# A change to a kernel

A Trainium2 kernel in Tile. Each change is traced through the code before it is run; then its result is given, and at the end why.

## The inputs

From the reference program:

~~~python
D_MODEL = 1024
BATCH = 1
SEQ = 2048
DEPTH = 1
GRID_W = 64
F32 = jnp.float32
EPS = 1e-6
HY_WIDTH = D_MODEL // 4
NA_HEAD_DIM = 64
NA_WIDTH = D_MODEL // 2
NA_HEADS = NA_WIDTH // NA_HEAD_DIM
POOL_WIDTH = D_MODEL // 4
POOL_WINDOWS = (2, 4, 8, 16)
POOL_GROUPS = len(POOL_WINDOWS)
POOL_GROUP_DIM = POOL_WIDTH // POOL_GROUPS
IN_WIDTH = 3 * HY_WIDTH + 3 * NA_WIDTH + POOL_WIDTH
SHORT_CONV = 3
FILTER_EMB = 33
FILTER_BANDS = (FILTER_EMB - 1) // 2
FILTER_HIDDEN = 64
DECAY_FAST = 0.3
DECAY_SLOW = 1.5
DECAY_TARGET = 1e-2
NA_KH_MAX = 8
NA_KW = 16
N_EXPERTS = 16
EC_CAPACITY = 2
EXPERT_FF = 2 * D_MODEL
kernel_name = 'hybrid_hyena_natten_pool_ecmoe_encoder'
_drawn_inputs = setup_inputs
def setup_inputs(seed: int = 0) -> dict:
    key = jax.random.key(seed)
    ks = jax.random.split(key, 24)
    n = lambda k, s, sc: jax.random.normal(k, s, F32) * sc
    gain = lambda k, s: 1.0 + 0.02 * jax.random.normal(k, s, F32)
    L_ = DEPTH
    return {
        'x': jax.random.normal(ks[0], (BATCH, SEQ, D_MODEL), F32),
        'norm1_g': gain(ks[1], (L_, D_MODEL)),
        'w_in': n(ks[2], (L_, D_MODEL, IN_WIDTH), D_MODEL ** -0.5),
        'hy_short_w': n(ks[3], (L_, SHORT_CONV, 3 * HY_WIDTH), SHORT_CONV ** -0.5),
        'hy_short_b': n(ks[4], (L_, 3 * HY_WIDTH), 0.02),
        'hy_f_w1': n(ks[5], (L_, FILTER_EMB, FILTER_HIDDEN), FILTER_EMB ** -0.5),
        'hy_f_b1': n(ks[6], (L_, FILTER_HIDDEN), 0.02),
        'hy_f_w2': n(ks[7], (L_, FILTER_HIDDEN, FILTER_HIDDEN), FILTER_HIDDEN ** -0.5),
        'hy_f_b2': n(ks[8], (L_, FILTER_HIDDEN), 0.02),
        'hy_f_wout': n(ks[9], (L_, FILTER_HIDDEN, 2 * HY_WIDTH), FILTER_HIDDEN ** -0.5),
        'hy_f_freq': gain(ks[10], (L_, FILTER_HIDDEN)),
        'hy_skip': n(ks[11], (L_, HY_WIDTH), 1.0),
        'na_rpb': n(ks[12], (L_, NA_HEADS, 2 * NA_KH_MAX - 1, 2 * NA_KW - 1), 0.02),
        'pool_w': n(ks[13], (L_, POOL_GROUPS, POOL_GROUP_DIM, POOL_GROUP_DIM), POOL_GROUP_DIM ** -0.5),
        'pool_scale': 1.0 + 0.1 * jax.random.normal(ks[14], (L_, POOL_WIDTH), F32),
        'mix_norm_g': gain(ks[15], (L_, D_MODEL)),
        'w_out': n(ks[16], (L_, D_MODEL, D_MODEL), D_MODEL ** -0.5),
        'norm2_g': gain(ks[17], (L_, D_MODEL)),
        'w_router': n(ks[18], (L_, D_MODEL, N_EXPERTS), D_MODEL ** -0.5),
        'w_gate': n(ks[19], (L_, N_EXPERTS, D_MODEL, EXPERT_FF), D_MODEL ** -0.5),
        'w_up': n(ks[20], (L_, N_EXPERTS, D_MODEL, EXPERT_FF), D_MODEL ** -0.5),
        'w_down': n(ks[21], (L_, N_EXPERTS, EXPERT_FF, D_MODEL), EXPERT_FF ** -0.5),
        'final_g': gain(ks[22], (D_MODEL,)),
    }
def setup_inputs(seed=0):
    import zlib
    import numpy as np
    out = dict(_drawn_inputs(seed))
    spreads = {}
    factors = {'hy_short_b': 3.504,
     'hy_f_b1': 3.81,
     'hy_f_b2': 3.735,
     'hy_f_freq': 4.953,
     'na_rpb': 4.748,
     'mix_norm_g': 3.292,
     'norm2_g': 4.972,
     'final_g': 2.827}
    for name, (base, spread) in spreads.items():
        noise = np.random.default_rng([zlib.crc32(name.encode()), seed]).standard_normal(out[name].shape)
        drawn = base * np.exp(spread * noise) if base else spread * noise
        out[name] = __import__('jax').numpy.asarray(drawn.astype(out[name].dtype))
    for name, factor in factors.items():
        out[name] = (out[name] * factor).astype(out[name].dtype)
    return out
~~~

## The kernel

This version passes the check below. Parts that the changes do not touch are left out, as marked.

~~~python
import contextlib
import itertools
import math
import numpy as np
import concourse.bass as bass
import concourse.tile as tile
from concourse import mybir
F = mybir.dt.float32
R = mybir.dt.float32r
BF = mybir.dt.bfloat16
I32 = mybir.dt.int32
U32 = mybir.dt.uint32
AF = mybir.ActivationFunctionType
OP = mybir.AluOpType
AX = mybir.AxisListType
PSUM = bass.MemoryType.PSUM
DRAM = bass.MemoryType.DRAM
L = 2048
D = 1024
EPS = 1e-6
NE = 16
CAP = 256
FF = 2048
BIG = 1.0e30
DIGITS = (4, 4, 4, 3)
MAGIC = 12582912.0
TWO_PI_BELOW = 6.283185
F1, F2, H1, HZ, HY = 0,0,0,0,0
def _parts(m):
    m = np.ascontiguousarray(m).astype(np.float32)
    h = ((m.view(np.uint32) + np.uint32(0x800)) & np.uint32(0xFFFFF000)).view(np.float32)
    return h, m - h
def _consts():
    c = {}
    c["ident"] = np.eye(128, dtype=np.float32)
    n1 = np.arange(128)
    n2 = np.arange(16)
    n = 16 * n1[:, None] + n2[None, :]
    j = np.arange(64)
    fwd = np.zeros((128, 16, 2, 64, 2))
    inv = np.zeros((64, 2, 16, 2, 128))
    for a in range(2):
        k1 = 2 * j + a
        th = 2.0 * np.pi * ((n[:, :, None] * k1[None, None, :]) % 4096) / 4096.0
        fwd[:, :, a, :, 0] = np.cos(th)
        fwd[:, :, a, :, 1] = -np.sin(th)
        tt = np.transpose(th, (2, 1, 0))
        inv[:, 0, :, a, :] = np.cos(tt) * (2.0 / 4096.0)
        inv[:, 1, :, a, :] = -np.sin(tt) * (2.0 / 4096.0)
    alt = 1.0 - 2.0 * (n1 % 2)
    fwd[:, :, 0, 0, 1] = alt[:, None]
    inv[0, 1, :, 0, :] = alt[None, :] * (2.0 / 4096.0)
    c["dft_f"] = np.stack(_parts(fwd.reshape(128, 16, 2, 128)), axis=2)
    c["dft_g"] = np.ascontiguousarray(fwd.reshape(128, 16, 2, 128)).astype(np.float32)
    c["dft_i"] = np.ascontiguousarray(inv.reshape(128, 16, 2, 128)).astype(np.float32)
    k2 = np.arange(16)
    ph = 2.0 * np.pi * ((n2[:, None] * k2[None, :]) % 16) / 16.0
    cs, sn = np.cos(ph), np.sin(ph)
    ph32 = 2.0 * np.pi * ((n2[:, None] * (1 + 2 * k2[None, :])) % 32) / 32.0
    c32, s32 = np.cos(ph32), np.sin(ph32)
    z = np.zeros((4, 2, 16, 2, 4, 16))
    iv = np.zeros((2, 4, 16, 4, 2, 16))
    for s in range(4):
        z[s, 0, :, 0, s, :] = cs
        z[s, 1, :, 0, s, :] = sn
        z[s, 0, :, 1, s, :] = -sn
        z[s, 1, :, 1, s, :] = cs
        iv[0, s, :, s, 0, :] = cs.T
        iv[1, s, :, s, 0, :] = -sn.T
        iv[0, s, :, s, 1, :] = sn.T
        iv[1, s, :, s, 1, :] = cs.T
    z0, iv0 = z.copy(), iv.copy()
    z0[0] = 0.0
# ... lines 74 to 108 left out
    edge = np.zeros((128, 2, 16), f32)
    for g, w in enumerate((2, 4, 8, 16)):
        rows = slice((g % 2) * 64, (g % 2) * 64 + 64)
        wr[rows, g // 2] = 1.0 / w
        for q in range(16):
            tt = q if q < 8 else L - 16 + q
            cnt = min(L, tt + w // 2) - max(0, tt - w // 2)
            edge[rows, g // 2, q] = f32(1.0) / f32(cnt)
    c["pool_e"] = np.concatenate([wr, edge.reshape(128, 32)], axis=1)
    p = np.arange(128)
    c["same_e"] = (p[:, None] % 16 == p[None, :] % 16).astype(f32)
    c["prev_e"] = ((p[:, None] % 16 == p[None, :] % 16) & (p[:, None] // 16 < p[None, :] // 16)).astype(f32)
    jt = np.array([[q * 4.0 ** (n - 1 - k) * 2.0 ** (-9 * ph) for q in range(4)]
                   for ph, n in enumerate(DIGITS) for k in range(n)], f32)
    c["search"] = np.tile(jt.reshape(1, -1), (128, 1))
    c["iota"] = np.tile(np.arange(256, dtype=f32)[None], (128, 1))
# ... lines 125 to 129 left out
def _layouts(a):
    f = np.zeros((128, 451), np.float32)
    f[0:33, 0:64] = a["hy_f_w1"][0]
    for h in range(2):
        r = slice(h * 64, h * 64 + 64)
        f[r, 64 + h * 64:128 + h * 64] = a["hy_f_w2"][0]
        f[r, 192:448] = a["hy_f_wout"][0][:, h * 256:h * 256 + 256]
        for q, n in enumerate(("hy_f_b1", "hy_f_b2", "hy_f_freq")):
            f[r, 448 + q] = a[n][0]
    g = np.zeros((128, 258), np.float32)
# ... lines 140 to 148 left out
    return {"par_f": f, "par_p": g, "par_h": h, "rpb_r": np.ascontiguousarray(rpb).reshape(120, 31)}
def _bc(ap, n, rows=128):
    return bass.AP(tensor=ap.tensor, offset=ap.offset, ap=[[0, rows], [1, n]])
class Trunk:
    def __init__(self, tc, i, o, c):
        self.tc, self.nc, self.i, self.o, self.c = tc, tc.nc, i, o, c
        self.n = 0
    def name(self, s):
        self.n += 1
        return f"{s}_{self.n}"
    def sb(self, pool, shape, tag, dt=F, bufs=None):
        kw = {} if bufs is None else {"bufs": bufs}
        return pool.tile(list(shape), dt, tag=tag, name=self.name(tag), **kw)
    def bank(self, tag, shape=(128, 512)):
        pool, bufs = self.psb[tag]
        return pool.tile(list(shape), F, tag=tag, name=self.name(tag), bufs=bufs)
    def rms(self, pool, ss, n, w):
        a = self.sb(pool, [128, w], f"rms_a{w}", bufs=2)
        self.nc.gpsimd.tensor_scalar(a, ss, 1.0 / n, EPS, op0=OP.mult, op1=OP.add)
        r = self.sb(pool, [128, w], f"rms_r{w}", bufs=2)
        self.nc.gpsimd.tensor_tensor(r, a, self.mhalf[:, 0:w], op=OP.pow)
        self.mark = self.nc.cur_bb.bb.instructions[-1]
        return r
    def split(self, hi, lo, src):
        self.nc.scalar.activation(hi, src, AF.Copy)
        self.nc.vector.tensor_tensor(lo, src, hi.bitcast(F), op=OP.subtract)
    def mm3(self, out, lh, ll, rh, rl, start, stop):
        mm = self.nc.tensor.matmul
        mm(out, lhsT=lh, rhs=rh, start=start, stop=False)
        mm(out, lhsT=lh, rhs=rl, start=False, stop=False)
        mm(out, lhsT=ll, rhs=rh, start=False, stop=stop)
    def prep(self, pool, early, chunk, out):
        nc = self.nc
        x = self.i["x"].rearrange("b s d -> (b s) d")
        th = self.sb(pool, [128, 8, 512], "hT_h", R, bufs=2)
        tl = self.sb(pool, [128, 8, 512], "hT_l", R, bufs=2)
        out[chunk] = th, tl
        for t in range(4):
            xt = self.sb(early, [128, D], "x0", bufs=4)
            nc.sync.dma_start(xt, x[(chunk * 4 + t) * 128:(chunk * 4 + t + 1) * 128])
            if chunk + t == 0:
                nc.sync.dma_start(self.g1, _bc(self.i["norm1_g"], D))
            sq = self.sb(pool, [128, D], "e2", BF, bufs=4)
            ss = self.sb(pool, [128, 1], "ss1", bufs=3)
            nc.scalar.activation(sq, xt, AF.Square, accum_out=ss)
            rs = self.rms(pool, ss, D, 1)
            nc.vector.scalar_tensor_tensor(xt, xt, rs, self.g1, op0=OP.mult, op1=OP.mult)
            for q in range(2):
                pt = self.bank("tp")
                for d in range(4):
                    dd = q * 4 + d
                    nc.tensor.transpose(pt[:, d * 128:(d + 1) * 128], xt[:, dd * 128:(dd + 1) * 128], self.ident)
                pv = pt.rearrange("p (d t) -> p d t", d=4)
                self.split(th[:, q * 4:q * 4 + 4, t * 128:(t + 1) * 128],
                           tl[:, q * 4:q * 4 + 4, t * 128:(t + 1) * 128], pv)
            yield
    def proj(self, pool, early):
        nc, i = self.nc, self.i
        w_in = i["w_in"][0].rearrange("(c p) n -> p c n", p=128)
        self.g1 = self.sb(early, [128, D], "g1", bufs=1)
        ht = {}
        for _ in self.prep(pool, early, 0, ht):
            pass
        groups = ((1, 2), (0, 9), (7, 8), (5, 6), (3, 4))
        for half, group in itertools.product(range(2), groups):
            if 3 in group:
                rows = slice(half * 16, half * 16 + 16)
                for k, (c0, k0, nk) in enumerate(self.CB):
                    nc.gpsimd.dma_start(self.Vc[k][rows], self.Vd.rearrange("(r c) n -> r c n", c=64)[rows, k0:k0 + nk])
            w = {}
            for s in group:
                wh, wl = [], []
                for q in range(2):
                    raw = self.sb(pool, [128, 4, 256], "w1_r", bufs=2)
                    nc.sync.dma_start(raw, w_in[:, q * 4:q * 4 + 4, s * 256:(s + 1) * 256])
                    h = self.sb(pool, [128, 4, 256], "w1_h", R, bufs=4)
                    l = self.sb(pool, [128, 4, 256], "w1_l", R, bufs=4)
                    self.split(h, l, raw)
                    wh += [h[:, d] for d in range(4)]
                    wl += [l[:, d] for d in range(4)]
                w[s] = wh, wl
            for ch in range(2):
                chunk = half * 2 + ch
                ahead = None
                if group == groups[-1] and chunk == 1 or group == groups[0] and ch == 0:
                    ahead = self.prep(pool, early, chunk + 1, ht)
                for s, m in itertools.product(group, range(2)):
                    if ahead:
                        next(ahead)
                    self.slab(pool, s, m, chunk, *w[s], *ht[chunk])
                    yield half, s
    def slab(self, pool, s, m, chunk, wh, wl, hh, hl):
        nc = self.nc
        pt = self.bank("mm")
        if s in (7, 8):
            for t2 in range(2):
                sl = slice((m * 2 + t2) * 128, (m * 2 + t2 + 1) * 128)
                for d in range(8):
                    self.mm3(pt[:, t2 * 256:(t2 + 1) * 256], hh[:, d, sl], hl[:, d, sl],
                             wh[d], wl[d], d == 0, d == 7)
            ev = self.sb(pool, [128, 2, 256], "e2", bufs=4)
            nc.scalar.activation(ev, pt.rearrange("p (a b) -> p a b", a=2), AF.Copy)
            t0 = (chunk * 4 + m * 2) * 128
            dst = self.Vd[t0:t0 + 256, (s - 7) * 256:(s - 6) * 256]
            nc.scalar.dma_start(dst.rearrange("(a p) n -> p a n", p=128), ev)
            return
        for d in range(8):
            self.mm3(pt, wh[d][:, m * 128:(m + 1) * 128], wl[d][:, m * 128:(m + 1) * 128],
                     hh[:, d, :], hl[:, d, :], d == 0, d == 7)
        tok = slice(chunk * 512, chunk * 512 + 512)
        if s in (3, 4):
            qh = self.sb(pool, [128, 4, 8, 16], "e2", R, bufs=4)
            ql = self.sb(pool, [128, 4, 8, 16], "e2", R, bufs=4)
            pv = pt.rearrange("p (r b c) -> p b r c", r=8, b=4)
            nc.scalar.activation(qh[:, 0:2], pv[:, 0:4:3], AF.Copy, scale=-0.125)
            nc.scalar.activation(qh[:, 2:4], pv[:, 1:3], AF.Copy, scale=-0.125)
            for k, b in enumerate(self.QB):
                nc.vector.scalar_tensor_tensor(ql[:, k], pv[:, b], -0.125, qh[:, k].bitcast(F),
                                               op0=OP.mult, op1=OP.subtract)
            r0 = (s - 3) * 256 + m * 128
            for eng, dst, src in ((nc.scalar, self.QHd, qh), (nc.gpsimd, self.QLd, ql)):
                eng.dma_start(dst[r0:r0 + 128, tok].bitcast(F), src.rearrange("p b r c -> p (b r c)").bitcast(F))
        elif s in (5, 6):
            kh = self.sb(pool, [128, 512], "e2", R, bufs=4)
            kl = self.sb(pool, [128, 512], "e2", R, bufs=4)
            self.split(kh, kl, pt)
            r0 = (s - 5) * 256 + m * 128
            nc.scalar.dma_start(self.KHd[r0:r0 + 128, tok].bitcast(F), kh.bitcast(F))
            nc.gpsimd.dma_start(self.KLd[r0:r0 + 128, tok].bitcast(F), kl.bitcast(F))
        else:
            ev = self.sb(pool, [128, 512], "e2", bufs=4)
            nc.scalar.activation(ev, pt, AF.Copy)
            r0 = (s if s < 3 else 3) * 256 + m * 128
            nc.scalar.dma_start(self.Ud[r0:r0 + 128, tok], ev)
    def filt(self, pool):
        nc, i, c = self.nc, self.i, self.c
        sb = lambda shape, tag, dt=F, bufs=1: self.sb(pool, shape, tag, dt, bufs)
        t2 = lambda shape=(128, 512), dt=F: sb(shape, "t2", dt, 8)
        t4 = lambda shape, dt=F: sb(shape, "t4", dt, 5)
        pf = sb([128, 451], "f_par")
        nc.gpsimd.dma_start(pf, c["par_f"])
        if HZ + HY + F2 < 3:
            nc.gpsimd.dma_start(self.d3, c["dft_3"])
        if HZ + HY + F2 > 0:
            nc.gpsimd.dma_start(self.d2.bitcast(F), c["dft_2"])
        w1, w2, wo = pf[0:33, 0:64], pf[:, 64:192], pf[:, 192:448]
# ... lines 295 to 297 left out
        def sine(out, src, b):
            u, k, r = t2(), t2(), t2()
            nc.vector.tensor_scalar(u, src, par[:, b:b + 1], par[:, 3:4], op0=OP.add, op1=OP.mult)
            nc.vector.tensor_scalar(k, u, MAGIC, None, op0=OP.add)
            nc.vector.scalar_tensor_tensor(r, k, MAGIC, u, op0=OP.subtract, op1=OP.subtract, reverse1=True)
            nc.scalar.activation(out, r, AF.Sin, scale=TWO_PI_BELOW)
        hid = sb([128, L], "f_hid")
        for b in range(4):
            fe = t4([33, 2, 512])
            nc.gpsimd.dma_start(fe, c["feat"][:, :, b * 512:(b + 1) * 512])
            p1 = self.bank("fl")
# ... lines 309 to 317 left out
        for q in range(8):
            n0 = 2 * q
            dec = t4([128, 2, 2, 256])
            nc.gpsimd.dma_start(dec, c["decay"][:, n0:n0 + 2])
            if F1:
                fm = sb([128, 2, 2, 2, 128], "f_dft", R, 2)
                nc.gpsimd.dma_start(fm.bitcast(F), c["dft_f"][:, n0:n0 + 2])
# ... lines 325 to 329 left out
                pf = self.bank("fl", (128, 2, 256))
                for e in range(2):
                    nc.tensor.matmul(pf[:, e, :], lhsT=hv[h * 64:h * 64 + 64, n0 + e, :], rhs=wo[h * 64:h * 64 + 64, :],
                                     start=True, stop=True)
                f = t2((128, 2, 256))
                nc.vector.tensor_tensor(f, pf, dec[:, :, h, :], op=OP.mult)
                fb.append(f)
            for a in range(2):
                eo, eh = t2((128, 2, 256), R), t2((128, 2, 256), R) if F1 else None
                nc.gpsimd.tensor_tensor(eo.bitcast(F), fb[0], fb[1], op=OP.subtract if a else OP.add)
                if F1:
                    self.split(eh, eo, eo.bitcast(F))
                pa = self.bank("tp", (128, 2, 256))
                for e in range(2):
                    if F1:
                        self.mm3(pa[:, e, :], fm[:, e, 0, a, :], fm[:, e, 1, a, :], eh[:, e, :], eo[:, e, :], True, True)
                    else:
                        nc.tensor.matmul(pa[:, e, :], lhsT=fm[:, e, a, :], rhs=eo[:, e, :].bitcast(F), start=True, stop=True)
                self.to_groups(t2((128, 2, 256)), self.Fd, a, n0, pa)
            yield
        for g4 in range(8):
            at, ah = t4([128, 4, 256], R), t4([128, 4, 256], R) if F2 else None
            nc.gpsimd.dma_start(at.bitcast(F), self.Fd[g4 * 4:g4 * 4 + 4].rearrange("g p n -> p g n"))
            if F2:
                self.split(ah, at, at.bitcast(F))
            ht = t4([128, 4, 256])
            for g2 in range(2):
                ph = self.bank("fl", (128, 2, 256))
                for e in range(2):
                    k, x = g2 * 2 + e, 0 if g4 + g2 + e else 2
                    if F2:
                        self.mm3(ph[:, e, :], self.d2[:, 0, x], self.d2[:, 1, x], ah[:, k, :], at[:, k, :], True, True)
                    else:
                        nc.tensor.matmul(ph[:, e, :], lhsT=self.d3[:, x], rhs=at[:, k, :].bitcast(F), start=True, stop=True)
                nc.scalar.activation(ht[:, g2 * 2:g2 * 2 + 2, :], ph, AF.Copy)
            nc.scalar.dma_start(self.Hd[g4 * 4:g4 * 4 + 4].rearrange("g p n -> p g n"), ht)
            yield
    def to_groups(self, ev, dst, a, n0, pa):
        self.nc.scalar.activation(ev, pa, AF.Copy)
        v = dst.rearrange("(a g) (r n) c -> a (g r) n c", a=2, n=16)
        self.nc.scalar.dma_start(v[a, :, n0:n0 + 2, :], ev)
    def hyena(self, pool):
        nc, i, c = self.nc, self.i, self.c
        sb = lambda shape, tag, dt=F, bufs=1: self.sb(pool, shape, tag, dt, bufs)
        t2 = lambda dt=F: sb([128, 2, 256], "t2", dt, 8)
        t4 = lambda shape, dt=F: sb(shape, "t4", dt, 5)
        ph = sb([128, 26], "hy_par")
        nc.gpsimd.dma_start(ph, c["par_h"])
        sw = ph[:, 0:18].rearrange("p (t k) -> p t k", k=3)
        sbias, skip = ph[:, 18:24], ph[:, 24:26]
        N = 1024
        def conv(t, y, part):
            u = t4([128, N + 2])
            a = part * N
            lo, hi = max(a - 1, 0), min(a + N + 1, L)
            if part == 0:
                nc.gpsimd.memset(u[:, 0:1], 0.0)
            else:
                nc.gpsimd.memset(u[:, N + 1:N + 2], 0.0)
            nc.gpsimd.dma_start(u[:, lo - a + 1:hi - a + 1], self.Ud[t * 128:(t + 1) * 128, lo:hi])
            nc.scalar.activation(y, u[:, 1:N + 1], AF.Identity, scale=sw[:, t, 1:2], bias=sbias[:, t:t + 1])
            nc.vector.scalar_tensor_tensor(y, u[:, 0:N], sw[:, t, 0:1], y, op0=OP.mult, op1=OP.add)
            nc.vector.scalar_tensor_tensor(y, u[:, 2:N + 2], sw[:, t, 2:3], y, op0=OP.mult, op1=OP.add)
        zs = [sb([128, L], f"hy_z{h}") for h in range(2)]
        for h in range(2):
            z = zs[h]
            for part in range(2):
                zp = z[:, part * N:part * N + N]
                x1 = t4([128, N])
                conv(2 + h, x1, part)
                conv(4 + h, zp, part)
                nc.gpsimd.tensor_tensor(zp, zp, x1, op=OP.mult)
                yield
        for q in range(8):
            n0 = 2 * q
            if H1:
                fm = sb([128, 2, 2, 2, 128], "f_dft", R, 2)
                nc.gpsimd.dma_start(fm.bitcast(F), c["dft_f"][:, n0:n0 + 2])
            else:
                fm = sb([128, 2, 2, 128], "f_dft", F, 2)
                nc.gpsimd.dma_start(fm, c["dft_g"][:, n0:n0 + 2])
            pt = self.bank("tp", (128, 2, 2, 128))
            for e in range(2):
                for h in range(2):
                    nc.tensor.transpose(pt[:, e, h, :], zs[h].rearrange("p (a b) -> p b a", b=16)[:, n0 + e, :], self.ident)
            if H1:
                zh, zl = t2(R), t2(R)
                self.split(zh, zl, pt.rearrange("p e h c -> p e (h c)"))
            else:
                zh = t2()
                nc.scalar.activation(zh, pt.rearrange("p e h c -> p e (h c)"), AF.Copy)
            for a in range(2):
                pa = self.bank("tp", (128, 2, 256))
                for e in range(2):
                    if H1:
                        self.mm3(pa[:, e, :], fm[:, e, 0, a, :], fm[:, e, 1, a, :], zh[:, e, :], zl[:, e, :], True, True)
                    else:
# ... lines 427 to 429 left out
        for g4 in range(8):
            gr = slice(g4 * 4, g4 * 4 + 4)
            at, ah = t4([128, 4, 256], R), t4([128, 4, 256], R) if HZ else None
            nc.gpsimd.dma_start(at.bitcast(F), self.Zd[gr].rearrange("g p n -> p g n"))
            if HZ:
                self.split(ah, at, at.bitcast(F))
            h1 = t4([128, 4, 256])
            h2 = t4([128, 4, 256])
            src = self.Hd[gr].rearrange("g p n -> p g n")
            nc.sync.dma_start(h1[0:64], src[0:64])
# ... lines 440 to 451 left out
            for g2 in range(2):
                gs = slice(g2 * 2, g2 * 2 + 2)
                first = [g4 * 4 + g2 * 2 + e == 0 for e in range(2)]
                pz = self.bank("fl", (128, 2, 256))
                for e in range(2):
                    k, x = g2 * 2 + e, 2 if first[e] else 0
                    if HZ:
                        self.mm3(pz[:, e, :], self.d2[:, 0, x], self.d2[:, 1, x], ah[:, k, :], at[:, k, :], True, True)
                    else:
                        nc.tensor.matmul(pz[:, e, :], lhsT=self.d3[:, x], rhs=at[:, k, :].bitcast(F), start=True, stop=True)
                y, y1, yh = t2(R), t2(), t2(R) if HY else None
                yf = y.bitcast(F)
                nc.vector.tensor_tensor(yf, pz, h1[:, gs], op=OP.mult)
                for q in range(2):
                    i0, o0 = slice(q * 64, q * 64 + 64), slice(64 - q * 64, 128 - q * 64)
                    nc.vector.tensor_tensor(y1[o0], pz[i0], h2[i0, gs], op=OP.mult)
                nc.vector.scalar_tensor_tensor(yf, y1, self.sign, yf, op0=OP.mult, op1=OP.add)
                if HY:
                    self.split(yh, y, yf)
                pb = self.bank("tp", (128, 2, 256))
                for e in range(2):
                    x = 3 if first[e] else 1
                    if HY:
                        self.mm3(pb[:, e, :], self.d2[:, 0, x], self.d2[:, 1, x], yh[:, e, :], y[:, e, :], True, True)
                    else:
# ... lines 477 to 489 left out
        for q in range(8):
            gi = sb([128, 2, 2, 128], "f_dft", F, 2)
            nc.gpsimd.dma_start(gi, c["dft_i"][:, q * 2:q * 2 + 2])
            bt = t4([128, 2, 2, 256])
            nc.gpsimd.dma_start(bt, bv[:, :, q * 2:q * 2 + 2, :])
            py = self.bank("fl", (128, 2, 2, 128))
# ... lines 496 to 509 left out
    def pooling(self, pool):
        nc, i, c = self.nc, self.i, self.c
        sb = lambda shape, tag, dt=F, bufs=1: self.sb(pool, shape, tag, dt, bufs)
        t4 = lambda shape: sb(shape, "po4", F, 3)
        pp_ = sb([128, 258], "po_par")
        nc.gpsimd.dma_start(pp_, c["par_p"])
# ... lines 516 to 521 left out
        N = 512
        W = N + 16
        add = lambda o, a, b: nc.vector.tensor_tensor(o, a, b, op=OP.add)
        for q in range(4):
            for h in range(2):
                u = t4([128, W])
                lo, hi = max(q * N - 8, 0), min(q * N + N + 8, L)
                if q == 0:
# ... lines 530 to 532 left out
                nc.gpsimd.dma_start(u[:, lo - q * N + 8:hi - q * N + 8], self.Ud[768 + h * 128:768 + (h + 1) * 128, lo:hi])
                a = t4([128, W])
                b = t4([128, W])
                add(a[:, 1:W], u[:, 0:W - 1], u[:, 1:W])
                if h == 0:
# ... lines 538 to 557 left out
    QB = (0, 3, 1, 2)
    CB = ((0, 0, 24), (16, 8, 32), (32, 24, 32), (48, 40, 24))
    RB = ((0, 0, 11), (8, 4, 15), (16, 12, 15), (24, 20, 12))
    def bias_tables(self, pool):
        nc = self.nc
        big = self.sb(pool, [128, 704], "t4", bufs=5)
        nc.gpsimd.memset(big, BIG)
        neg = self.sb(pool, [120, 31], "b_n")
# ... lines 566 to 568 left out
        cols = (((0, 9, 8, 0, 0, 1), (9, 7, 7, -1, 8, 0)), ((0, 16, 16, -1, 8, 0),), ((0, 9, 8, -1, 8, 0), (9, 7, 0, 0, 9, 1)))
        for k, cb in enumerate((0, 1, 3)):
            nk = self.CB[cb][2]
            nc.sync.dma_start(self.Cd[k].rearrange("q (x r) c -> (q x) (r c)", x=8), big[:, 0:15 * nk])
            yield
            for h in range(2):
                dst = self.Ce[k].rearrange("v q (x r) -> (v q x) r", x=4)[h * 512:h * 512 + 512]
                nc.sync.dma_start(dst.rearrange("(p x) r -> p x r", x=4),
                                  big[:, None, 0:22 * nk].to_broadcast([128, 4, 22 * nk]))
                yield
        for k, cb in enumerate((0, 1, 3)):
            nk = self.CB[cb][2]
            dst, src = self.Cd[k], self.Nd
            for q0, n, w, ws, d, ds in cols[k]:
                nc.sync.dma_start(
                    bass.AP(tensor=dst.tensor, offset=dst.offset + q0 * 120 * nk + w, ap=[[120 * nk + ws, n], [nk, 120], [1, 16]]),
                    bass.AP(tensor=src.tensor, offset=src.offset + d, ap=[[ds, n], [31, 120], [1, 16]]))
            yield
        for k, cb in enumerate((0, 1, 3)):
            nk = self.CB[cb][2]
            src = self.Cd[k]
            nc.sync.dma_start(self.Ce[k][:, :, 28 * nk:60 * nk],
                              bass.AP(tensor=src.tensor, offset=src.offset, ap=[[4 * nk, 8], [60 * nk, 32], [1, 32 * nk]]))
            yield
    def load_bias(self, tb, hg, rb, cb):
        k = (0, 1, 1, 2)[cb]
        row = 4 * self.CB[cb][2]
        src = self.Ce[k]
        parts = (((0, 4, 0, 1, 4, 0, 0, 11), (4, 4, 4, 0, 4, 1, 0, 15)), ((0, 4, 4, 0, 0, 1, 0, 15),), (),
                 ((5, 3, 5, 1, 7, 0, 3, 12),))[rb]
        for q0, n, v, vs, a, as_, d, nr in parts:
            self.nc.sync.dma_start(
                tb[q0 * 16:(q0 + n) * 16, d * row:(d + nr) * row],
                bass.AP(tensor=src.tensor, offset=src.offset + (v * 32 + hg) * 22 * row + a * row,
                        ap=[[vs * 32 * 22 * row + as_ * row, n], [44 * row, 16], [1, nr * row]]))
    def attention(self, kpool, get_pool):
        nc = self.nc
        kb = lambda shape, tag, dt=F, bufs=1: self.sb(kpool, shape, tag, dt, bufs)
        sb = lambda shape, tag, dt=F, bufs=1: self.sb(pool, shape, tag, dt, bufs)
        units = [(hg, rb, g) for hg in range(2) for rb in range(4) for g in range(2)]
        pool = None
# ... lines 610 to 613 left out
        def chunks_of(rb, wide):
            nkr, nkc = self.RB[rb][2], 32 if wide else 24
            rc = 5 if nkr == 15 and not wide else 4
            chunks = [(x, min(rc, nkr - x)) for x in range(0, nkr, rc)]
            full = sum(n == rc for x, n in chunks)
            parts = [(0, full, rc * nkc)]
            if full < len(chunks):
                parts.append((full, len(chunks), chunks[-1][1] * nkc))
            return chunks, parts
        def load(u):
            hg, rb, g = units[u]
            _, k0, nkr = self.RB[rb]
            src = lambda d, a, b: d[hg * 256:hg * 256 + 256].rearrange("(h p) t -> p h t", p=64)[:, :, a:b].bitcast(F)
            k = None
            if g == 0:
                k = kb([128, 4, 960], "at_k", R, 2)
                have = 0
                if rb:
                    _, p0, pn = self.RB[rb - 1]
                    have = (p0 + pn - k0) * 64
                    nc.gpsimd.tensor_copy(k[:, :, 0:have], keys[0][:, :, (k0 - p0) * 64:pn * 64])
                keys[0] = k
                for half, d in ((0, self.KHd), (1, self.KLd)):
                    nc.sync.dma_start(k[half * 64:half * 64 + 64, :, have:nkr * 64].bitcast(F),
                                      src(d, k0 * 64 + have, (k0 + nkr) * 64))
            q1 = kb([128, 4, 256], "at_q1", R, 2)
            q2 = low[u % 2]
# ... lines 641 to 643 left out
            for cb in (1,) if g else (0, 3):
                if rb == 0:
                    bias[cb] = kb([128, 60 * self.CB[cb][2]], f"at_t{cb}")
                self.load_bias(bias[cb], hg, rb, cb)
            return k, q1, q2
        def load_values(u):
            hg, rb, g = units[u]
            k0 = self.RB[rb][1]
            chunks, parts = chunks_of(rb, g)
            vs = []
            for cb in self.QB[g * 2:g * 2 + 2]:
                nkc = self.CB[cb][2]
                src = self.Vc[cb].rearrange("r c n -> (r c) n")[:, hg * 256:hg * 256 + 256]
                values = lambda t0, n, p: src[t0:t0 + n * p].rearrange("(i p) n -> p i n", p=p)
                if g:
                    if rb == 0:
                        wide[cb] = sb([128, 8, 256], f"at_vw{cb}")
                        nc.sync.dma_start(wide[cb], values(0, 8, 128))
                    v = wide[cb][:, k0 // 4:min(k0 // 4 + 4, 8)]
                else:
                    v = sb([128, 3, 256], "at_v", F, 2)
# ... lines 665 to 750 left out
        sb = lambda shape, tag, dt=F, bufs=1: self.sb(pool, shape, tag, dt, bufs)
# ... lines 752 to 773 left out
        sb = lambda shape, tag, dt=F, bufs=bufs: self.sb(pool, shape, tag, dt, bufs)
# ... lines 775 to 805 left out
        sb = lambda shape, tag, dt=F, bufs=1: self.sb(pool, shape, tag, dt, bufs)
# ... lines 807 to 891 left out
    def top_tokens(self, pool):
        nc = self.nc
        sb = lambda shape, tag, dt=F, bufs=1: self.sb(pool, shape, tag, dt, bufs)
        same, prev = self.masks
        jt = self.jt
        aff = self.pa[:, 0:256].bitcast(I32)
        def digits(ph):
            raw = sb([128, 256], "tk_raw", I32, 1)
            low = 30 - 2 * sum(DIGITS[:ph + 1])
            nc.vector.tensor_scalar(raw, aff, low, (1 << 2 * DIGITS[ph]) - 1, op0=OP.logical_shift_right, op1=OP.bitwise_and)
            yield
            d = sb([128, 256], "tk_d", BF, 2)
            nc.vector.tensor_scalar(d, raw, 2.0 ** (-9 * ph), None, op0=OP.mult)
            part.append(d)
            yield
# ... lines 907 to 909 left out
        r = 0
        for ph, n in enumerate(DIGITS):
            if ph == 0:
                v = part[0]
# ... lines 914 to 954 left out
        part = []
        for k, m in enumerate((gt, eq)):
            run = sb([128, 256], f"tk_run{k}")
            nc.vector.tensor_tensor_scan(run, m, zero, off[:, k:k + 1], op0=OP.add, op1=OP.add)
# ... lines 959 to 966 left out
    def experts(self, pool):
        nc, i = self.nc, self.i
        sb = lambda shape, tag, dt=F, bufs=1: self.sb(pool, shape, tag, dt, bufs)
        wg = i["w_gate"][0].rearrange("e (c p) n -> e p c n", p=128)
        wu = i["w_up"][0].rearrange("e (c p) n -> e p c n", p=128)
# ... lines 972 to 983 left out
        def weights(src):
            raw = sb(list(src.shape), "mo_raw", F, 3)
            nc.sync.dma_start(raw, src)
            h = sb(list(src.shape), "mo_wh", R, 3)
            l = sb(list(src.shape), "mo_wl", R, 3)
            self.split(h, l, raw)
            return h, l
# ... lines 991 to 1014 left out
        def lookahead(e):
# ... lines 1016 to 1019 left out
            for h in range(2):
                for q in range(2):
                    pt = self.bank("tp", (128, 4, 128))
                    for d in range(4):
                        dd = q * 4 + d
                        nc.tensor.transpose(pt[:, d, :], xg[h][:, dd * 128:(dd + 1) * 128], self.ident)
                    sl = (slice(None), slice(q * 4, q * 4 + 4), slice(h * 128, h * 128 + 128))
                    self.split(xh[sl], xl[sl], pt)
                    self.first = nc.cur_bb.bb.instructions[-1]
# ... lines 1029 to 1034 left out
        for e in range(NE):
# ... lines 1036 to 1038 left out
            for f in range(8):
                if e == 0 and f == 1:
                    late.close()
                    late.enter_context(self.tc.issue_after(first))
                if e == 1 and f == 0:
                    late.close()
                acc = []
                for src in (wg, wu):
                    w, wlo = weights(src[e, :, :, f * 256:f * 256 + 256])
                    pt = self.bank("mm", (128, 2, 256))
                    for m in range(2):
                        ms = slice(m * 128, m * 128 + 128)
                        for d in range(8):
                            self.mm3(pt[:, m, :], w[:, d, ms], wlo[:, d, ms], xh[:, d, :], xl[:, d, :], d == 0, d == 7)
# ... lines 1053 to 1056 left out
                self.split(hh[:, f * 2:f * 2 + 2], hl[:, f * 2:f * 2 + 2], s)
                if f == 3 and e + 1 < NE:
                    nxt = lookahead(e + 1)
            po = [[self.bank("mm") for n in range(2)] for h in range(2)]
            for u in range(8):
                w, wlo = weights(wd[e, :, u * 2:u * 2 + 2, :])
                for h in range(2):
                    for n in range(2):
                        for d in range(2):
                            dd = u * 2 + d
                            ts = slice(h * 128, h * 128 + 128)
                            ns = slice(n * 512, n * 512 + 512)
                            self.mm3(po[h][n], hh[:, dd, ts], hl[:, dd, ts], w[:, d, ns], wlo[:, d, ns], dd == 0, dd == 15)
            last = e == NE - 1
            if last:
                self.final_all(pool, gf, out)
            for h in range(2):
                off = bass.IndirectOffsetOnAxis(ap=idx[:, h:h + 1].bitcast(U32), axis=0)
                y = sb([128, D], "mo_y", F, 2)
                if not last:
                    for n in range(2):
                        nc.scalar.activation(y[:, n * 512:n * 512 + 512], po[h][n], AF.Copy, scale=gate[:, h:h + 1])
                    nc.gpsimd.indirect_dma_start(out=self.Acc, out_offset=off, in_=y, in_offset=None, compute_op=OP.add)
                else:
                    xa = sb([128, D], "mo_xa", F, 2)
                    nc.gpsimd.indirect_dma_start(out=xa, out_offset=None, in_=self.Acc, in_offset=off)
                    for n in range(2):
                        ns = slice(n * 512, n * 512 + 512)
                        nc.vector.scalar_tensor_tensor(xa[:, ns], po[h][n], gate[:, h:h + 1], xa[:, ns],
                                                       op0=OP.mult, op1=OP.add)
                    self.final_norm(pool, y, xa, gf)
                    nc.gpsimd.indirect_dma_start(out=out, out_offset=off, in_=y, in_offset=None)
    def final_norm(self, pool, y, x, gf):
        ss = self.sb(pool, [128, 1], "fn_ss", bufs=2)
        self.nc.scalar.activation(y, x, AF.Square, accum_out=ss)
        rs = self.rms(pool, ss, D, 1)
        self.nc.vector.scalar_tensor_tensor(y, x, rs, gf, op0=OP.mult, op1=OP.mult)
    def final_all(self, pool, gf, out):
        for t in range(16):
            rows = slice(t * 128, t * 128 + 128)
            x = self.sb(pool, [128, D], "mo_xa", bufs=2)
            self.nc.sync.dma_start(x, self.Acc[rows])
            y = self.sb(pool, [128, D], "mo_y", bufs=2)
            self.final_norm(pool, y, x, gf)
            self.nc.sync.dma_start(out[rows], y)
    def run(self, stages=("all",), dbg=None):
        tc, nc = self.tc, self.nc
        from contextlib import ExitStack
        with ExitStack() as st:
            pool = lambda name, **k: st.enter_context(tc.tile_pool(name=name, bufs=1, **k))
            dr = pool("dram", space=DRAM)
            cp = pool("consts")
            dt = lambda n, s, d=F: dr.tile(list(s), d, name=n)
            self.Ud = dt("Ud", [1024, L])
            self.Vd = dt("Vd", [L, 512])
            self.Vc = [dt(f"Vc{k}", [32, cb[2], 512]) for k, cb in enumerate(self.CB)]
            self.QHd, self.QLd, self.KHd, self.KLd = [dt(n, [512, L], R) for n in ("QHd", "QLd", "KHd", "KLd")]
            self.Fd, self.Hd, self.Zd, self.Bd = [dt(n, [32, 128, 256]) for n in ("Fd", "Hd", "Zd", "Bd")]
# ... lines 1115 to 1117 left out
            self.mixers = ((self.Yhd, 0, 2), (self.Yad, 2, 4), (self.Ypd, 6, 2))
            self.Cd = [dt(f"Cd{k}", [16, 120, n]) for k, n in enumerate((24, 32, 24))]
            self.Nd = dt("Nd", [120, 31])
            self.Acc = dt("Acc", [L, D])
            self.Hr = dt("Hr", [L, D + NE])
            self.ident = cp.tile([128, 128], F, name="ident")
            nc.sync.dma_start(self.ident, self.c["ident"])
            self.ones = cp.tile([128, 1], F, name="ones")
            nc.vector.memset(self.ones, 1.0)
            self.mhalf = cp.tile([128, 16], F, name="mhalf")
            nc.vector.memset(self.mhalf, -0.5)
            self.sign = cp.tile([128, 1], F, name="sign")
            nc.gpsimd.memset(self.sign[0:64], -1.0)
            nc.gpsimd.memset(self.sign[64:128], 1.0)
            self.Ce = [dt(f"Ce{k}", [8, 32, 88 * n]) for k, n in enumerate((24, 32, 24))]
            def psum(name, **bufs):
                p = tc.alloc_tile_pool(name=name, bufs=1, space=PSUM, reuse_waits="tile")
                self.psb.update({k: (p, v) for k, v in bufs.items()})
                return p
            def sbuf(name, side):
                return tc.alloc_tile_pool(name=name, bufs=1, side=side, reuse_waits="tile")
            def steps(gen, n=None):
                for _ in gen:
                    if n is not None:
                        n -= 1
                        if n == 0:
                            return True
                return False
            self.psb = {}
            left, right = "left", "right"
            psf = psum("psum_f", fl=2)
            psa = psum("psum_a", mm=3, tp=3)
            proj = sbuf("proj", left)
            fpool = sbuf("filt", right)
            if HZ + HY + F2 < 3:
                self.d3 = self.sb(proj, [128, 4, 128], "d3")
            if HZ + HY + F2 > 0:
                self.d2 = self.sb(proj, [128, 2, 4, 128], "d2", R)
            side, bias = self.filt(fpool), self.bias_tables(fpool)
            mark = kpool = hy = None
            n = 0
            for half, s in self.proj(proj, fpool):
                n += 1
                if not half:
                    mark = mark or self.mark
                    with tc.issue_after(mark):
                        steps(side, 1)
                        if n > 10 and n % 2 == 0:
                            steps(bias, 1)
                    continue
                if hy is None and s == 0:
                    steps(side)
                    steps(bias)
                    fpool.release()
                    hpool = sbuf("hyena", right)
                    hy, side = self.hyena(hpool), self.pooling(hpool)
                    n = 0
                if hy is not None and kpool is None:
                    n += 1
                    if n > 8:
                        steps(side, 1)
                    if not steps(hy, 3):
                        steps(side)
                        hpool.release()
                        kpool = sbuf("attnk", right)
            psa.release()
            psf.release()
            psa = psum("psum_b", s=3, tp=3, o=2)
            pools = {}
            def left_pools():
                proj.release()
                pools["wo"] = sbuf("wo", left)
                pools["early"] = sbuf("early", left)
                pools["attn"] = sbuf("attn", left)
                return pools["attn"]
            at = self.attention(kpool, left_pools)
            n = 0
            for _ in at:
                n += 1
                if n == 2:
                    wo = self.load_wo(pools["wo"])
                elif n > 9:
                    with tc.issue_after(self.mark_act), tc.issue_after(self.mark_dve):
                        if n % 6 == 0:
                            steps(wo, 1)
                        if n == 108:
                            ready = self.mix(pools["early"], 0)
            steps(wo)
            psa.release()
            kpool.release()
            pools["attn"].release()
            psa = psum("psum_c", mm=4, tp=2, s=1, o=1)
            tpool = sbuf("topk", right)
            self.jt = self.sb(tpool, [128, sum(DIGITS), 4], "search")
            nc.scalar.dma_start(self.jt, self.c["search"].rearrange("p (r q) -> p r q", q=4))
            self.slot = self.sb(tpool, [128, 256], "slot")
            self.masks = []
            for n in ("same_e", "prev_e"):
                raw = self.sb(tpool, [128, 128], "tk_raw", bufs=1)
                nc.scalar.dma_start(raw, self.c[n])
                m = self.sb(tpool, [128, 128], n, BF)
                nc.vector.tensor_copy(m, raw)
                self.masks.append(m)
            opool = sbuf("outp", right)
            self.out_proj(opool, ready)
            opool.release()
            pools["early"].release()
            pools["wo"].release()
            self.top_tokens(tpool)
            psa.release()
            psa = psum("psum_d", mm=6, tp=2)
# ... lines 1229 to 1233 left out
_INS = ["x", "norm1_g", "w_in", "hy_short_w", "hy_short_b", "hy_f_w1", "hy_f_b1", "hy_f_w2", "hy_f_b2",
        "hy_f_wout", "hy_f_freq", "hy_skip", "na_rpb", "pool_w", "pool_scale", "mix_norm_g", "w_out",
        "norm2_g", "w_router", "w_gate", "w_up", "w_down", "final_g"]
def kernel(**inputs):
# ... lines 1238 to 1242 left out
    for n in _INS:
        a = np.ascontiguousarray(inputs[n])
        arrays[f"in_{n}"] = a
        i[n] = nc.dram_tensor(f"in_{n}", a.shape, mybir.dt.from_np(a.dtype), kind="ExternalInput").ap()
    arrays.update({f"c_{n}": a for n, a in (_consts() | _layouts(inputs)).items()})
    for n in [n[2:] for n in arrays if n.startswith("c_")]:
        a = arrays[f"c_{n}"]
        c[n] = nc.dram_tensor(f"c_{n}", a.shape, mybir.dt.from_np(a.dtype), kind="ExternalInput").ap()
    o = nc.dram_tensor("out_0", (1, L, D), F, kind="ExternalOutput").ap()
# ... lines 1252 to 1256 left out
~~~

## The check

Each version is built for the chip and then run in the instruction-level simulator with its race detector on. The run must end, and the outputs must be finite and agree with the reference within bounds. A version can fail by a data race, a semaphore race, a deadlock, NaN or inf, wrong values, a read of memory that it has not written, or a refusal by the build. The simulator fills memory that was never written with NaN and refuses most reads of bytes that still belong to an earlier tile. Tile gives a tile its slot at its first write; tiles of one tag take their slots in the order in which the code first writes them, while other ready work may be reordered; a deadlock over slots is found when the kernel is built.

## Change 1, to the kernel above

~~~diff
--- before.py
+++ after.py
@@ -25,7 +25,7 @@
 DIGITS = (4, 4, 4, 3)
 MAGIC = 12582912.0
 TWO_PI_BELOW = 6.283185
-F1, F2, H1, HZ, HY = 0,0,0,0,0
+F1, F2, H1, HZ, HY = 0, 0, 0, 0, 0
 def _parts(m):
     m = np.ascontiguousarray(m).astype(np.float32)
     h = ((m.view(np.uint32) + np.uint32(0x800)) & np.uint32(0xFFFFF000)).view(np.float32)
@@ -211,10 +211,8 @@
             pass
         groups = ((1, 2), (0, 9), (7, 8), (5, 6), (3, 4))
         for half, group in itertools.product(range(2), groups):
-            if 3 in group:
-                rows = slice(half * 16, half * 16 + 16)
-                for k, (c0, k0, nk) in enumerate(self.CB):
-                    nc.gpsimd.dma_start(self.Vc[k][rows], self.Vd.rearrange("(r c) n -> r c n", c=64)[rows, k0:k0 + nk])
+            if 3 in group and not half:
+                self.copy_values(half)
             w = {}
             for s in group:
                 wh, wl = [], []
@@ -237,6 +235,10 @@
                         next(ahead)
                     self.slab(pool, s, m, chunk, *w[s], *ht[chunk])
                     yield half, s
+    def copy_values(self, half):
+        rows = slice(half * 16, half * 16 + 16)
+        for k, (c0, k0, nk) in enumerate(self.CB):
+            self.nc.gpsimd.dma_start(self.Vc[k][rows], self.Vd.rearrange("(r c) n -> r c n", c=64)[rows, k0:k0 + nk])
     def slab(self, pool, s, m, chunk, wh, wl, hh, hl):
         nc = self.nc
         pt = self.bank("mm")
@@ -372,7 +374,7 @@
         nc, i, c = self.nc, self.i, self.c
         sb = lambda shape, tag, dt=F, bufs=1: self.sb(pool, shape, tag, dt, bufs)
         t2 = lambda dt=F: sb([128, 2, 256], "t2", dt, 8)
-        t4 = lambda shape, dt=F: sb(shape, "t4", dt, 5)
+        t4 = lambda shape, dt=F: sb(shape, "t4", dt, 6)
         ph = sb([128, 26], "hy_par")
         nc.gpsimd.dma_start(ph, c["par_h"])
         sw = ph[:, 0:18].rearrange("p (t k) -> p t k", k=3)
@@ -1176,8 +1178,9 @@
                     n += 1
                     if n > 8:
                         steps(side, 1)
-                    if not steps(hy, 3):
+                    if not steps(hy, 4):
                         steps(side)
+                        self.copy_values(1)
                         hpool.release()
                         kpool = sbuf("attnk", right)
             psa.release()
~~~

### Trace

1. The hunks, in order.
 - The flag tuple `F1, F2, H1, HZ, HY` gets spaces; the values stay zero.
 - In `proj`, the inline copy from `self.Vd` to `self.Vc[k][rows]` at the head of group (3, 4) becomes `if 3 in group and not half: self.copy_values(half)`. Only half 0 copies there now.
 - New method `copy_values(half)`: four gpsimd DMAs, DRAM to DRAM, rows `half*16 .. half*16+16`.
 - In `hyena`, tag `t4` goes from 5 to 6 slots.
 - In `run`, `steps(hy, 3)` becomes `steps(hy, 4)`, and `self.copy_values(1)` stands between `steps(side)` and `hpool.release()`.

2. Flags. All five are zero before and after, so the same branches build. Nothing changes.

3. `copy_values` itself. The body has the old expression with `self.nc` in place of `nc`. `rows`, `self.CB`, `self.Vc` and `self.Vd` are all defined: `CB` is a class attribute, and `Vc` and `Vd` are set in `run`. For half 1 `rows` is 16..32. `Vd` viewed as `(r c) n -> r c n` with c=64 gives token rows 1024..2047. The four copies take columns 0..24, 8..40, 24..56 and 40..64 of each grid row, so together they cover all 64 columns. Shapes `[16, nk, 512]` agree on both sides. The operand forms are the old ones, legal for a plain DMA from GpSimd.

4. Half 0. The groups run (1,2), (0,9), (7,8), (5,6), (3,4). At the head of (3,4) with half 0, slabs for s = 7, 8 and chunks 0, 1 have been written by `nc.scalar.dma_start(dst..., ev)`, with `t0 = (chunk * 4 + m * 2) * 128` = 0, 256, 512, 768. Rows 0..1023 are complete, and the copy of grid rows 0..15 follows them in the code. That half stays covered by the dependency on the `Vd` tile.

5. The writers of `Vd` rows 1024..2047. These are slabs s = 7, 8 for chunks 2 and 3, with t0 = 1024, 1280, 1536, 1792. They belong to half 1, group (7,8). Each group yields 2 chunks x 2 values of s x 2 values of m = 8 times. Numbering half 1's yields from 1: (1,2) is 1..8, (0,9) is 9..16, (7,8) is 17..24, (5,6) is 25..32, (3,4) is 33..40. The last `Vd` write is emitted just before yield 24. The old copy stood after yield 32.

6. Where does the new call fall? `hy is None and s == 0` first holds at yield 9. `n` becomes 0, and the same iteration goes on to the next `if` and makes call 1 of `steps(hy, 4)`. Call j is therefore made at yield 8 + j. `steps` returns True after four more yields of `hy`, and False when the generator ends first. With Y yields in `hyena`, the False comes at call floor(Y/4) + 1, and `copy_values(1)` is emitted at yield 9 + floor(Y/4).

7. Count Y. The printed conv part yields once per `part` and `h`: 4. The forward loop `for q in range(8)` has three lines left out (427 to 429). Its twin in `filt` ends in one matmul, one `to_groups` and one `yield`, which fits three lines: 8. The loop `for g4 in range(8)` and the last loop `for q in range(8)` have their ends left out. At one yield per trip they give 8 + 8, so Y = 28. A few more yields around the x0 convolution would make about 32.

8. For Y = 28 the calls run: call 1 (yield 9) takes items 1..4, call 4 (yield 12) takes 13..16, call 7 (yield 15) takes 25..28, and call 8 (yield 16) returns False. For Y = 32 it is call 9, yield 17. The copy would be safe only from yield 24 on, which needs floor(Y/4) >= 15, so Y >= 60. From the 12 likely in the first two loops, the last two would have to give 48 in 16 trips, three each. The tails are partly unseen, so this is not proved, but the granularity of `filt` (one per trip of q and of g4) speaks against it.

9. Does anything order the copy behind the later writes? The dependency is recorded as instructions are emitted. At yield 16 no write of rows 1024..2047 of `Vd` exists; at yield 17 only s = 7, m = 0, chunk 2 does. The copy therefore has no writer to wait for on those rows, and the later slab DMAs become write-after-read successors that wait for the copy. This is an ordered wrong read, so no race is reported. The bytes read are never-written DRAM, and no second copy of half 1 remains, since `not half` removed it.

10. Who consumes it? `load_values` takes `self.Vc[cb].rearrange("r c n -> (r c) n")` for every row block. With `wide[cb]` loaded as `values(0, 8, 128)`, it reads 1024 rows, beyond the first 16*32 = 512. The stale half would reach attention if the run got that far.

11. Faster hyena against `Ud`. The first convs read rows 256..767, from s = 1, 2, emitted by yield 8. The x0 rows 0..255 of chunk 3 are emitted before yields 13 and 14. Items 21..24 come in call 6, at yield 14, so an x0 conv placed after the 20th yield still follows its writes. The placing of that conv is in left-out lines. Pooling reads rows 768 and up, from s = 9, finished before yield 16; `n > 8` starts at yield 17, and a full `steps(side)` at yield 16 also follows them. No second fault is established here.

12. `t4` with six slots. The largest printed tile is `[128, 1026]` float32, 4104 bytes per partition, so the pool grows by about 4 KiB after `fpool.release()`. The total on both sides cannot be formed from the printed lines. More slots of a tag cannot add a wait for a slot.

13. Weighing. The leading finding is the half-1 value copy emitted around yield 16 or 17 of half 1, before the group that fills `Vd` rows 1024..2047. It rests on `hyena` yielding fewer than 60 times, which the printed structure makes likely. On every schedule the DMA would then read never-written memory. That read is met first; NaN in the attention values would be its consequence. The forecast is a failure by a read of unwritten memory.

Verdict before the run: it reads memory that it has not written, or goes out of bounds (chance of passing: 13 in 100).

### Result

The version produced NaN or inf.

~~~text
NonfiniteError: Vd_61 has 147456 nan elements, 75%
~~~

## Trying a fix

Step 13 found this. `Vd_61` at 75% of 16·24·512 matches the first half-1 copy: 147456 NaN, 49152 = 8·24·256 written, so only s = 7, chunk 2 preceded it. The call must follow every half-1 slab; after the `proj` loop guarantees that without depending on hyena's yields.

~~~diff
--- before.py
+++ after.py
@@ -1181,7 +1181,7 @@
                     if not steps(hy, 4):
                         steps(side)
-                        self.copy_values(1)
                         hpool.release()
                         kpool = sbuf("attnk", right)
+            self.copy_values(1)
             psa.release()
             psf.release()
~~~

After the loop all writes of `Vd` rows 1024 to 2047 are recorded, so the four copies wait for them, and `attention` comes later in the code. No tile of SBUF or PSUM is added, and the six `t4` slots already passed the build. Remaining risks are a changed GpSimd DMA order with a semaphore race, or a fault in the faster hyena that the NaN read hid; both look small. Chance of passing: 86 in 100.

The patched version passed the check.

The pass confirms that the call's place was the fault; the patched version was not run on a chip. The patch cures it, and gives up issuing half 1's copy at the handover to `attnk`. "The call must follow every half-1 slab" is too broad: only the eight slabs of s = 7 and 8 matter, emitted by yield 24. The head of group (3, 4), the place before the change, would therefore do too. No run tested another hunk alone.

## Why change 1 failed

Tile records dependencies from the access history as the code emits instructions. A copy waits only for the writes emitted before it; later writes queue behind it, so the order is fixed but wrong and no race is reported. Before the change the copy stood at the head of group (3, 4), past yield 24. A chip would be harmed (not run): `Vc` would take stale DRAM bytes, and attention reads `Vc`.

The trace in hindsight. The cause forecast was right, the form was not: step 13 put "a read of unwritten memory" first and NaN after it, while the message reports NaN in the source itself.

Steps 5 and 9 decided it: writers last until yield 24, and a copy emitted earlier has nothing to wait for on the rows whose writers come later. Step 9's "The bytes read are never-written DRAM" is too broad, since a quarter of the NaN operand had been written. Its "no writer to wait for on those rows" is false for the same reason: the copy waited for the slabs that wrote that quarter.

Step 7, "Y = 28", and "about 32" were guesses over left-out lines of `hyena`. The written quarter fits two slabs, hence yield 18 and floor(Y/4) = 9, so Y is 36 to 39. Step 8's cases for Y = 28 and Y = 32 are therefore not the one that ran, and step 13's "around yield 16 or 17" is early by one or two. Step 13's "before the group that fills `Vd` rows 1024..2047" is false too: the copy came inside that group, after two of its eight slabs. The bound Y >= 60 stands, and the result settles that doubt.

Steps 11 and 12 left points open in unprinted lines; the patched version keeps both the faster stepping and six `t4` slots, so neither makes the check fail.

To carry over. When a copy moves between interleaved generators, count at which yield it is now emitted and which writers of its source are emitted by then; Tile orders it only behind those. A NaN count divided by the operand's size can tell how many writers came first.
